# A change to a kernel

A Trainium2 kernel in raw Bass. Each change is traced through the code before it is run; then its result is given, and at the end why.

## The inputs

From the reference program:

~~~python
D_MODEL = 1024
BATCH = 1
SEQ = 512
DEPTH = 2
HEAD_DIM = 64
A_WIDTH = D_MODEL // 2
A_HEADS = A_WIDTH // HEAD_DIM
CHUNK = 128
B_WIDTH = D_MODEL // 2
CONV_WIDTH = 31
IN_WIDTH = 2 * A_WIDTH + 2 * B_WIDTH
ATTN_HEADS = D_MODEL // HEAD_DIM
DILATED_PATTERNS = ((128, 1), (512, 4), (2048, 16))
BLOCK = 128
ROPE_THETA = 10000.0
D_FF = 2816
FFN_CONV_WIDTH = 3
EPS = 1e-6
NEG = -1e30
NSA_Q_HEADS = 6
NSA_KV_HEADS = 2
NSA_HPG = NSA_Q_HEADS // NSA_KV_HEADS
NSA_WIDTH = NSA_Q_HEADS * HEAD_DIM
N_BRANCH = 3
NSA_KV_COLS = N_BRANCH * 2 * NSA_KV_HEADS * HEAD_DIM
CMP_BLOCK = 32
CMP_STRIDE = 16
CMP_HIDDEN = 64
SEL_BLOCK = 64
SEL_TOP_N = 16
WINDOW = 512
FORCE_SCORE = 1.0e4
GLA_HEADS = 6
GLA_DK = 32
GLA_DV = 64
GLA_WIDTH = GLA_HEADS * GLA_DV
GLA_GATE_RANK = 16
GLA_GATE_NORM = 16.0
GLA_CHUNK = 64
POOL_WINDOWS = (2, 4, 8, 16)
POOL_GROUPS = 4
POOL_GROUP = 64
POOL_WIDTH = POOL_GROUPS * POOL_GROUP
MIX_WIDTH = NSA_WIDTH + GLA_WIDTH + POOL_WIDTH
D_FF_2 = 4 * D_MODEL
def setup_inputs(seed=0):
    out = dict(first_inputs(seed))
    for name, value in second_inputs(seed + 1).items():
        if name != "x":
            out[name + "_2"] = value
    return out
def setup_inputs(seed=0):
    import zlib
    import numpy as np
    out = dict(_drawn_inputs(seed))
    spreads = {}
    factors = {'even_norm_g': 2.928,
     'even_b_in': 2.966,
     'even_v_ln_g': 8.0,
     'even_v_ln_b': 8.0,
     'even_b_s': 5.792,
     'even_conv_ln_g': 4.707,
     'even_conv_ln_b': 5.315,
     'odd_norm_g': 8.0,
     'ffn_norm_g': 2.909,
     'ffn_conv_b': 2.888,
     'cmp_pos_2': 22.687,
     'gla_b_gate_2': 8.0,
     'gla_norm_g_2': 23.32,
     'pool_scale_2': 22.406,
     'cmp_w1_2': 2.687}
    for name, (base, spread) in spreads.items():
        noise = np.random.default_rng([zlib.crc32(name.encode()), seed]).standard_normal(out[name].shape)
        drawn = base * np.exp(spread * noise) if base else spread * noise
        out[name] = jnp.asarray(drawn.astype(out[name].dtype))
    for name, factor in factors.items():
        out[name] = (out[name] * factor).astype(out[name].dtype)
    return out
~~~

## The kernel

This version passes the check below. Parts that the changes do not touch are left out, as marked.

~~~python
from contextlib import ExitStack
import numpy as np
import concourse.bass as bass
from concourse import mybir
F32 = mybir.dt.float32
F32R = mybir.dt.float32r
I32 = mybir.dt.int32
ALU = mybir.AluOpType
ACT = mybir.ActivationFunctionType
AX = mybir.AxisListType
P = 128
T = 512
TT = T // P
D = 1024
DC = D // P
# ... lines 16 to 30 left out
HD = 64
PAIRS = D // P
NSA_PAIRS = 3
# ... lines 34 to 58 left out
O_QKV = F_DOWN[0] + FC
O_OUT = O_QKV + 3 * PAIRS
F_UP[1] = O_OUT + DC
# ... lines 62 to 66 left out
OUTS = {"even": (E_OUT, 4, 4), "f0": (F_DOWN[0], 0, FC), "odd": (O_OUT, 0, PAIRS), "f1": (F_DOWN[1], 0, FC)}
# ... lines 68 to 93 left out
TABLES = [("identity", P), ("ones", P), ("eps", 2), ("pick", TT), ("swap2", P), ("cumulate", P), ("head_mean", P),
# ... lines 95 to 107 left out
UNIT0 = [PAIRS, PAIRS + 2 * NSA_PAIRS]
# ... lines 109 to 131 left out
def make_tables():
    t = {}
    i = np.arange(P)
    t["identity"] = np.eye(P)
# ... lines 136 to 140 left out
    for base in (0, HD):
# ... lines 142 to 166 left out
    last = CMP_STRIDE * np.arange(N_CMP)[None, None, :] + CMP_BLOCK - 1
# ... lines 168 to 176 left out
def program(nc, wstream, xt, vecs, tables, spatial_w, spatial_b, gate_w, pool_w, cmp_w1, cmp_w2, cmp_p, out):
    with ExitStack() as ctx:
# ... lines 179 to 182 left out
        PS = ctx.enter_context(nc.psum_tensor("PS", [P, 8, T], F32))
# ... lines 184 to 198 left out
        def tab(name):
            at, w = TAB_AT[name]
            return TAB[:, at:at + w]
# ... lines 202 to 225 left out
        with ExitStack() as odd:
# ... lines 227 to 229 left out
            OH = sb("OH", [P, PAIRS, T], F32R, scope=odd)
            OL = sb("OL", [P, PAIRS, T], F32R, scope=odd)
            VRAW = sb("VRAW", [P, T], scope=odd)
            QR = sb("QR", [P, T], scope=odd)
            KR = sb("KR", [P, T], scope=odd)
# ... lines 235 to 238 left out
            VT = sb("VT", [P, TT, P], scope=odd)
# ... lines 240 to 353 left out
        o_v = sem("o_v")
        o_cos = sem("o_cos")
# ... lines 356 to 358 left out
        o_turn = sem("o_turn")
        o_vt = sem("o_vt")
        o_hi = sem("o_hi")
        o_lo = sem("o_lo")
# ... lines 363 to 365 left out
        at_p = sem("at_p")
# ... lines 367 to 467 left out
        def _(pool):
# ... lines 469 to 477 left out
            def fold(dst, src, last, ready, at):
                for n in range(1, last + 1):
                    pool.wait_ge(ready, at + n + 1)
                    ins = pool.tensor_tensor(dst, src[:, 0, :] if n == 1 else dst, src[:, n, :], ALU.add)
                    if n < last:
                        pool.drain()
# ... lines 484 to 493 left out
            for l in range(DEPTH2):
# ... lines 495 to 502 left out
                for n in range(2):
                    pool.wait_ge(z_kept, Z_TILES * l + Z_PU[n] + 1)
                    if n:
                        pool.drain()
                    src, width = PU[:, n, :], 1
                    for dst in (PA, PD) if n == 0 else (PA, PD, PA, PD):
                        first = 2 * width - 1
                        pool.tensor_tensor(dst[:, first:], src[:, first:], src[:, first - width:POOL_PAD + T - width], ALU.add)
                        pool.drain()
                        src, width = dst, 2 * width
                    for half, win in ((0, PA), (1, PD)):
                        rows = slice(half * HD, (half + 1) * HD)
                        early = tab("inv_count")[rows, n * POOL_PAD:(n + 1) * POOL_PAD]
                        pool.tensor_tensor(win[rows, 0:POOL_PAD], win[rows, POOL_PAD:2 * POOL_PAD], early, ALU.mult)
                        pool.drain()
                        pool.tensor_scalar(win[rows, 2 * POOL_PAD:], win[rows, 2 * POOL_PAD:],
                                           tab("inv_window")[rows, n:n + 1], None, ALU.mult)
                        pool.drain()
# ... lines 521 to 529 left out
        def _(act):
            def split_hi(i, c, first=False):
                b = c % 2
                act.wait_ge(w_loaded[b], 16 * (i + c // 2 + 1))
                if not first:
                    act.wait_ge(tile_done, 2 * i + c - 1)
                act.activation(WH[:, b, :], RAW[:, b, :], ACT.Copy).then_inc(w_hi, 1)
# ... lines 537 to 540 left out
            def bring_root(nm):
                n = NORM[nm][1]
                act.activation(WARM[:, n:n + 1], tab("ones")[:, 0:1], ACT.Sqrt)
            def root(nm, bank, width):
                n = NORM[nm][1]
                eps = tab("eps")[:, 1:2] if nm.startswith("ln") else tab("eps")[:, 0:1]
# ... lines 547 to 549 left out
            def rows_hi(buf, base):
                for n in range(DC):
                    act.wait_ge(n_row, base + n + 1)
                    act.activation(HH[:, n, :], buf[:, n, :], ACT.Copy).then_inc(h_hi, 1)
# ... lines 554 to 564 left out
            split_hi(0, 0, first=True)
# ... lines 566 to 568 left out
            split_hi(0, 1, first=True)
            root("even", 2, D)
            def products(first, last):
                for k in range(first, last):
# ... lines 573 to 576 left out
                    else:
                        if k > RING:
                            act.wait_ge(e_tap, k - RING)
                        ins = act.activation(Y[:, RING_AT + k % RING, :], src, ACT.Copy, scale=w)
                    ins.then_inc(e_prod, 1)
            for j in range(HC):
                split_hi(0, 2 * j + 2)
                split_hi(0, 2 * j + 3)
                for k in range(j * DIAG // HC, (j + 1) * DIAG // HC):
                    ins = act.activation(TAPD[:, k, :], tab("identity"), ACT.Identity,
# ... lines 587 to 600 left out
            def y_high(n):
                act.wait_ge(e_y, n + 1)
                act.activation(HH[:, n, :], Y[:, n, :], ACT.Copy).then_inc(h_hi, 1)
            for j in range(HC):
                s = 2 * HC + j
                split_hi(0, s + 2)
# ... lines 607 to 611 left out
            split_hi(0, 14)
# ... lines 613 to 619 left out
            split_hi(0, 15)
# ... lines 621 to 623 left out
            split_hi(0, 16)
            gelu(14)
            products(28, TAPS)
            for t in range(TT):
                act.wait_ge(e_vt, t + 1)
                act.activation(VTOK[:, t, :], PS[:, TURN_BANK[t], :], ACT.Copy).then_inc(e_vtok, 1)
            split_hi(0, 17)
# ... lines 631 to 638 left out
            act.activation(RSTDV[:], PS[:, 7, :], ACT.Copy).then_inc(e_wide, 1)
            y_high(3)
            for n in range(HC):
                if n % 2 == 0:
                    split_hi(0, E_OUT + 2 + n // 2)
# ... lines 644 to 646 left out
                act.drain()
                act.activation(HH[:, HC + n, :], Y[:, HC + n, :], ACT.Copy).then_inc(h_hi, 1)
            split_hi(0, E_OUT + 4)
            act.wait_ge(r_loaded, 32)
            bring_root("f0")
            for j in range(4):
                split_hi(0, E_OUT + 5 + j)
# ... lines 654 to 661 left out
            def conv_ffn(l):
                base = F_UP[l] // 2
                cv = f"ffn_conv{l}"
                split_hi(base, 1)
# ... lines 666 to 675 left out
                def high(i):
                    act.wait_ge(f_mid, FC * l + i + 1)
                    act.activation(MH[:, bass.ds(i, 1), :], MID[:], ACT.Copy).then_inc(f_mhi, 1)
                split_hi(base, 2)
                last_tap(0, 0, first=True)
                split_hi(base, 3)
                last_tap(0, 1)
                gate(0)
                with act.Fori(1, FC) as i:
                    split_hi(base + i, 2)
                    last_tap(i, 0)
                    high(i - 1)
                    split_hi(base + i, 3)
# ... lines 689 to 693 left out
                for j in range(FC):
                    if j:
                        split_hi(0, F_DOWN[l] + j + 1)
# ... lines 697 to 710 left out
            def keep_pt(u, PT=PT):
                for part in range(2):
                    for e in range(2):
                        act.wait_ge(at_pt, 4 * u + 2 * part + e + 1)
                        act.activation(PT[:, e, TURNED_SBUF[part]], head_banks(e)[:, TURNED_PSUM[part]], ACT.Copy)\
                           .then_inc(at_ptc, 1)
            def moves(side, m, c):
                act.wait_ge(tile_done, O_QKV + 6 * m + c + 1)
                for head in range(0, P, HD):
                    for to, at in ((head, head + HD // 2), (head + HD // 2, head)):
                        ins = act.activation(RT[to:to + HD // 2, side, :], PS[at:at + HD // 2, c % 2, :], ACT.Copy)
                ins.then_inc(o_raw, 1)
            def keep_vt(j):
                act.wait_ge(o_turn, j + 1)
                act.activation(VT[:].rearrange("p (a b) c -> p a (b c)", a=2), PS[:, 4:8:3, T // 2:], ACT.Copy).then_inc(o_vt, 1)
            def high_q(j):
                act.wait_ge(o_rope, 2 * j + 2)
                for e in range(2):
                    own = slice(e * HD, (e + 1) * HD)
                    ins = act.activation(QS[own, e, :], QR[own, :], ACT.Copy, scale=-SCORE_SCALE)
                ins.then_inc(o_high, 1)
            def high_k(j):
                act.wait_ge(o_rope, 2 * j + 1)
                for e in range(2):
                    own, other = slice(e * HD, (e + 1) * HD), slice((1 - e) * HD, (2 - e) * HD)
                    act.activation(KS[own, e, :], KR[own, :], ACT.Copy)
                    ins = act.activation(KS[other, e, :], KR[own, :], ACT.Copy)
                ins.then_inc(o_high, 1)
            def heads_out(j):
                act.wait_ge(at_o, j + 1)
                act.activation(OH[:, bass.ds(j, 1), :], PS[:, 2, :], ACT.Copy).then_inc(o_hi, 1)
            base = O_QKV // 2
            split_hi(base, 1)
# ... lines 744 to 751 stand in the diff
            def pair_step(m, r, last=False):
                j = 2 * m + r
                c = 3 * r + 4
                moves(0, m, c - 1)
                exps(j)
                keep_vt(j)
                split_hi(base + 3 * m, c + 1)
                keep_pt(j)
                split_hi(base + 3 * m, c + 2)
                moves(1, m, c)
                if not last:
                    split_hi(base + 3 * m, c + 3)
                high_k(j + 1)
                high_q(j + 1)
                heads_out(j)
                if last:
                    split_hi(base + 3 * m, c + 3)
            with act.Fori(0, PAIRS // 2 - 1) as m:
                for r in range(2):
# ... lines 771 to 784 stand in the diff
            conv_ffn(1)
            split_hi(0, L_IN[0] + 1)
            root("final", 2, D)
            rows_hi(X, ROWS["final"])
            def layer_norm(nm, fill):
                bring_root(nm)
                squares(NB2, X, range(DC), n_cent, CENT[nm])
                root(nm, 3, D)
                bias = nm.replace("_", "_b")
                for n in range(DC):
                    act.wait_ge(n_row, ROWS[nm] + n + 1)
                    if fill is not None:
                        act.activation(HH[:, n, :], NB2[:, n, :], ACT.Identity, bias=vec(bias, n)).then_inc(h_hi, 1)
                    act.activation(X[:, n, :], NB2[:, n, :], ACT.Identity, bias=vec(bias, n)).then_inc(x_new, 1)
            def mix_layer(l):
                z0 = L_IN[l]
                def high_queries(jj):
                    act.wait_ge(r_done, 6 * l + 3 + jj)
                    act.wait_ge(*((g_ms, 3 * l + 1), (g_at, 3 * l + 3), (g_o, 3 * l + 3))[jj])
                    act.wait_ge(*((g_at, 3 * l + 2), (g_o, 3 * l + 2), (g_o, 3 * l + 3))[jj])
                    for e in range(2):
                        own = slice(e * HD, (e + 1) * HD)
                        ins = act.activation(ZS[own, Z_QS[jj][e], :], ZT[own, Z_Q[jj], :], ACT.Copy)
                    ins.then_inc(k_high, 1)
                def high_keys(b):
                    act.wait_ge(r_done, 6 * l + (2, 6)[b])
                    if b:
                        act.wait_ge(g_o, 3 * l + 3)
                    for e in range(2):
                        own = slice(e * HD, (e + 1) * HD)
                        ins = act.activation(keys_high(b, e, own), ZT[own, Z_KL[b], :], ACT.Copy)
                    ins.then_inc(k_own, 1)
                    act.wait_ge(k_own, 2 * l + b + 1)
                    for e in range(2):
                        own, other = slice(e * HD, (e + 1) * HD), slice((1 - e) * HD, (2 - e) * HD)
                        ins = act.activation(keys_high(b, e, other), keys_high(b, e, own).bitcast(F32), ACT.Copy)
                    ins.then_inc(k_high, 1)
                def hi(s):
                    split_hi(0, z0 + s)
                def take(s):
                    act.wait_ge(tile_done, z0 + s + 1)
                    ps = PS[:, z_bank(s), :]
                    if s == Z_GATE:
                        ins = act.activation(ZT[:, s, :], ps, ACT.Identity, bias=tab("bias_row"))
                    elif s in Z_PU:
                        act.wait_ge(m_zero, l + 1)
                        ins = act.activation(PU[:, Z_PU.index(s), POOL_PAD:], ps, ACT.Copy)
                    else:
                        ins = act.activation(ZT[:, s, :], ps, ACT.Copy, scale=-SCORE_SCALE if s in Z_Q else 1.0)
                    ins.then_inc(z_kept, 1)
                def gate_logs():
# ... lines 836 to 838 left out
                    act.drain()
                    act.activation(LS[:], LS[:], ACT.Exp, scale=-1.0)
                    act.drain()
# ... lines 842 to 846 left out
                def growth():
                    act.wait_ge(g_cum, l + 1)
                    act.activation(BC[:], PS[0:GK, 4:6, :], ACT.Copy, scale=1.0 / 16)
                    act.drain()
# ... lines 851 to 863 left out
                def keep_values(b):
                    act.wait_ge(v_turn, 2 * l + b + 1)
                    act.activation(VTS[:, b, :, :], PS[:, (3, 1)[b], :].rearrange("p (a b) -> p a b", a=TT), ACT.Copy)\
                       .then_inc(v_kept, 1)
                def keep_compressed():
                    act.wait_ge(c_kv, l + 1)
                    act.activation(KCS[:], PS[:, 5, 0:N_CMP], ACT.Copy)
                    act.wait_ge(m_zero, l + 1)
                    for i in range(TT):
                        ins = act.activation(VCS[CMP_ROW * i:CMP_ROW * i + N_CMP, i, :], PS[0:N_CMP, 6, 0:P], ACT.Copy)
# ... lines 874 to 877 left out
                def cmp_keep(jj):
                    act.wait_ge(c_t, NSA_PAIRS * l + jj + 1)
                    act.activation(PTC, PS[:, turned_bank(jj), 0:2 * P].rearrange("p (e t) -> p e t", e=2), ACT.Copy)\
# ... lines 881 to 885 left out
                def keep_gla_keys():
                    act.wait_ge(g_kt, l + 1)
                    view = KTOK[:].rearrange("p (a b) c -> p a (b c)", a=2)
                    act.activation(view[:, 0, :], PS[:, 4, 0:4 * GK], ACT.Copy)
                    act.activation(view[:, 1, :], PS[:, 7, 0:4 * GK], ACT.Copy).then_inc(g_ktok, 1)
                def keep_gla_values():
                    act.wait_ge(g_vt, l + 1)
                    for n in range(3):
                        ins = act.activation(GVTOK[:, :, n * P:(n + 1) * P],
                                             PS[:, 2 + n, :].rearrange("p (a b) -> p a b", a=TT), ACT.Copy)
                    ins.then_inc(g_vtok, 1)
                def gla_out(n):
                    act.wait_ge(g_o, 3 * l + n + 1)
                    act.activation(ZT[:, Z_GV + n, :], PS[:, 7, :], ACT.Copy)
                    act.activation(ZT[:, SQ[n], :], PS[:, 7, :], ACT.Square).then_inc(g_ok, 1)
                def gla_root(n):
                    act.wait_ge(g_ms, 3 * l + n + 1)
                    act.wait_ge(g_ki, l + 1)
                    act.activation(SD[n], PS[:, 4, :], ACT.Sqrt, bias=tab("eps")[:, 0:1]).then_inc(g_sd, 1)
                def bring_exp():
                    act.activation(WARM[:, 0:1], tab("ones")[:, 0:1], ACT.Exp)
# ... lines 907 to 909 left out
                def mix_high(c):
# ... lines 911 to 918 left out
                    act.activation(HH[:, c, :], mixed(c), ACT.Copy).then_inc(h_hi, 1)
# ... lines 920 to 1010 left out
            def square_ffn(l):
                for half in range(2):
                    up = L_IN[l] + Z_TILES + DC + half * 2 * F2H
                    done = F2C * l + F2H * half
                    with act.Fori(0, F2H // 2) as i:
                        for b in range(2):
                            act.wait_ge(tile_done, up + 2 * i + b + 1)
                            act.activation(RB[:, b, :], PS[:, b, :], ACT.Relu).then_inc(q_relu, 1)
                            split_hi(up // 2 + i, b + 2)
                            act.wait_ge(q_sq, done + 2 * i + b + 1)
                            act.activation(MH2[:, bass.ds(2 * i + b, 1), :], SB[:, b, :], ACT.Copy).then_inc(q_hi, 1)
                    last = l == DEPTH2 - 1 and half == 1
                    with act.Fori(1, F2H // 2 + (0 if last else 1)) as i:
                        for b in range(2):
                            split_hi((up + F2H) // 2 + i, b)
# ... lines 1026 to 1031 left out
        def _(pe):
            def project(i, c, bank=None):
                b = c % 2
                bank = b if bank is None else bank
                pe.wait_ge(w_lo, 2 * i + c + 1)
                for k in range(DC):
                    w = slice(k * P, (k + 1) * P)
                    pe.matmul(PS[:, bank, :], WH[:, b, w], HH[:, k, :], start=(k == 0), stop=False)
                    pe.matmul(PS[:, bank, :], WH[:, b, w], HL[:, k, :], start=False, stop=False)
                    last = pe.matmul(PS[:, bank, :], WL[:, b, w], HH[:, k, :], start=False, stop=(k == DC - 1))
                    if k == DC - 1:
                        last.then_inc(tile_done, 1)
# ... lines 1044 to 1056 left out
            def add_chunk(name, n, bank, high, low, ks=None):
                first, rows, count = OUTS[name]
                for k in range(count) if ks is None else ks:
                    slot, at = divmod(n * count + k, DC)
                    slot += first + rows
                    b, w = slot % 2, slice(at * P, (at + 1) * P)
                    pe.wait_ge(w_lo, slot + 1)
                    rh, rl = high[:, rows + k, :], low[:, rows + k, :]
                    pe.matmul(PS[:, bank, :], WH[:, b, w], rh, start=(rows + k == 0), stop=False)
                    pe.matmul(PS[:, bank, :], WH[:, b, w], rl, start=False, stop=False)
                    last = pe.matmul(PS[:, bank, :], WL[:, b, w], rh, start=False, stop=(k == count - 1))
                    if at == DC - 1:
                        last.then_inc(tile_done, 1)
                    elif k == count - 1:
                        last.then_inc(y_done, 1)
            def add_chunks(name, high, low, made, taken):
                for n in range(DC):
                    if n >= 4:
                        pe.wait_ge(x_ready, XR[taken] + n - 3)
                    if n == 0:
                        for k in range(OUTS[name][2]):
                            pe.wait_ge(made[0], made[1] + k + 1)
                            add_chunk(name, n, 4, high, low, (k,))
                    else:
                        add_chunk(name, n, 4 + n % 4, high, low)
            def sum_rows(buf, bank, waits, done):
                for q, (n, *wait) in enumerate(waits):
                    pe.wait_ge(*wait)
                    pe.matmul(PS[:, bank, :], tab("ones"), buf[:, n, :], start=(q == 0), stop=(q == len(waits) - 1))\
                      .then_inc(done, 1)
            def sum_squares(buf, n, bank, nm, final):
                pe.wait_ge(n_sq, NORM[nm][0] + n + 1)
                last = pe.matmul(PS[:, bank, :], tab("ones"), buf[:, n, :], start=(n == 0), stop=final)
                if final:
                    last.then_inc(n_sum, 1)
            def sum_folded(buf, nm):
                pe.wait_ge(n_part, PART[nm])
                pe.matmul(PS[:, 2, :], tab("ones"), buf[:, 0, :], start=True, stop=True).then_inc(n_sum, 1)
            def sum_last(bank, folded, buf, ready, at, nm, done):
                pe.wait_ge(n_part, PART[nm])
                pe.matmul(PS[:, bank, :], tab("ones"), folded, start=True, stop=False)
                pe.wait_ge(ready, at + DC)
                pe.matmul(PS[:, bank, :], tab("ones"), buf[:, DC - 1, :], start=False, stop=True).then_inc(done, 1)
            def sum_quarters(src, bank, ready, first, final):
                pe.wait_ge(*ready)
                for q in range(TT):
                    last = pe.matmul(PS[q * QUARTER:(q + 1) * QUARTER, bank, 0:P], tab("ones")[:, 0:QUARTER],
# ... lines 1104 to 1106 left out
            def widen(nm, bank):
                pe.wait_ge(n_inv, WIDE[nm])
                for q in range(TT):
                    pick = tab("pick")[:, q:q + 1].to_broadcast([P, P])
# ... lines 1111 to 1134 left out
            def tile(s):
                if s >= 2:
                    pe.wait_ge(e_z, s - 1)
                project(0, s)
# ... lines 1139 to 1159 left out
            for t in range(TT):
                for n in range(HC):
                    pe.wait_ge(e_vaff, n + 1)
                    last = pe.transpose(PS[:, TURN_BANK[t], n * P:(n + 1) * P], V[:, n, t * P:(t + 1) * P], tab("identity"))
# ... lines 1164 to 1182 left out
            for n in range(DC):
                if n == 0:
                    for k in range(4):
                        pe.wait_ge(h_lo, H_FILL["even_out"] + 4 + k + 1)
                        add_chunk("even", n, n, HH, HL, (k,))
                else:
                    add_chunk("even", n, n, HH, HL)
            def conv_ffn(l):
# ... lines 1191 to 1193 left out
                project(base, 1)
                with pe.Fori(1, FC) as i:
                    for b in range(2):
                        pe.wait_ge(f_z, 2 * FC * l + 2 * i + b - 1)
                        project(base + i, b)
# ... lines 1199 to 1214 left out
            def turn_p(u, PB=PB):
                for part, rows in enumerate(((2, 3), (0, 1))):
                    for e in range(2):
                        pe.wait_ge(at_p, 4 * u + 2 * part + e + 1)
                        for k, at in TURNED[part].items():
                            for i in rows:
                                if i >= k:
                                    last = pe.transpose(head_banks(e)[:, at:at + P],
                                                        PB[:, e, ROW_AT[i] + k * P:ROW_AT[i] + (k + 1) * P], tab("identity"))
                                    at += P
                        last.then_inc(at_pt, 1)
            def values(u, vt, PT=PT, bank=2):
                for part, rows in enumerate(((2, 3), (0, 1))):
                    pe.wait_ge(at_ptc, 4 * u + 2 * part + 2)
                    for k in TURNED[part]:
                        at = TURNED[part][k] - TURNED_PSUM[part].start + TURNED_SBUF[part].start
                        cols = slice(max(k, rows[0]) * P, (rows[1] + 1) * P)
                        for e in range(2):
                            last = pe.matmul(PS[e * HD:(e + 1) * HD, bank, cols], vt[:, k, e * HD:(e + 1) * HD],
                                             PT[:, e, at:at + cols.stop - cols.start], start=(part == 0 and k == 0),
                                             stop=(part == 1 and k == 1))
                last.then_inc(at_o, 1)
            base = O_QKV // 2
            def turn_v(j):
                pe.wait_ge(o_v, j + 1)
                for t in range(TT):
                    last = pe.transpose(PS[:, 4 + 3 * (t // 2), T // 2 + (t % 2) * P:T // 2 + (t % 2 + 1) * P],
                                        VRAW[:, t * P:(t + 1) * P], tab("identity"))
                last.then_inc(o_turn, 1)
            def pair_scores(j):
                def short(out, e, qs, ks, start):
                    own = slice(e * HD, (e + 1) * HD)
                    pe.matmul(out, QS[own, e, qs], KL[own, ks], start=start, stop=False)
                def full(out, e, qs, ks, stop):
                    return pe.matmul(out, QS[:, e, qs], KS[:, e, ks], start=False, stop=stop)
                pe.wait_ge(o_low, 2 * j + 2)
                scores(short, full, {})
# ... lines 1252 to 1259 stand in the diff
            pair_scores(0)
            def pair_step(m, r, last=False):
                j = 2 * m + r
                c = 3 * r + 4
                pe.wait_ge(o_v, j + 1)
                project(base + 3 * m, c)
                pe.wait_ge(o_vt, j + 1)
                turn_p(j)
                pe.wait_ge(o_cos, 2 * j + 3)
                project(base + 3 * m, c + 1)
                values(j, VT)
# ... lines 1271 to 1297 stand in the diff
            sum_quarters(NBF[:, 0, :], 2, (n_part, PART["final"]), True, False)
            sum_quarters(NBF[:, DC - 1, :], 2, (n_sq, NORM["final"][0] + DC), False, True)
            widen("final", 3)
            def layer_norm(nm):
                sum_last(0, MU[:], X, x_ready, XR[nm], nm, n_add)
                for n in range(DC):
                    sum_quarters(NB2[:, n, :], 3, (n_sq, NORM[nm][0] + n + 1), n == 0, n == DC - 1)
                widen(nm, 2)
            def mix_layer(l):
                z0 = L_IN[l]
                def tile(s):
                    if s >= 2:
                        kept(s - 1 if s >= Z_OG else s - 2)
                    if s in (Z_Q[2], Z_KW, Z_VW):
                        pe.wait_ge(r_done, 6 * l + 4 + s - Z_Q[2])
                    project(0, z0 + s, z_bank(s))
                def kept(s):
                    pe.wait_ge(z_kept, Z_TILES * l + s + 1)
                def gate_logits():
                    kept(Z_GATE)
                    for t in range(TT):
                        last = pe.transpose(PS[:, 6, t * P:(t + 1) * P], ZT[:, Z_GATE, t * P:(t + 1) * P], tab("identity"))
                    last.then_inc(g_gate, 1)
                    pe.wait_ge(m_loaded, M_LOADS * (l + 1))
                    for t in range(TT):
                        last = pe.matmul(PS[:, 2 + t // 2, (t % 2) * 2 * GK:(t % 2 + 1) * 2 * GK],
                                         ZT[0:RANK + 1, Z_GATE, t * P:(t + 1) * P], GW[:], start=True, stop=True)
                    last.then_inc(g_logit, 1)
                def cumulate():
                    pe.wait_ge(g_ls, l + 1)
                    for a in range(2):
                        for t in range(TT):
                            last = pe.matmul(PS[0:GK, 4 + a, t * P:(t + 1) * P], LS[:, t, a * GK:(a + 1) * GK], tab("cumulate"),
                                             start=True, stop=True)
                    last.then_inc(g_cum, 1)
                def swap(q):
# ... lines 1334 to 1336 left out
                    pe.matmul(PS[:, SWAPS[q][1], :], tab("swap2"), ZT[:, SWAPS[q][0], :], start=True, stop=True)\
# ... lines 1338 to 1346 left out
                def turn_values(b):
                    kept((Z_VS, Z_VW)[b])
                    for t in range(TT):
                        last = pe.transpose(PS[:, (3, 1)[b], t * P:(t + 1) * P], ZT[:, (Z_VS, Z_VW)[b], t * P:(t + 1) * P],
                                            tab("identity"))
# ... lines 1352 to 1371 left out
                def cmp_turn(jj):
                    pe.wait_ge(c_p, NSA_PAIRS * l + jj + 1)
                    for e in range(2):
                        last = pe.transpose(PS[:, turned_bank(jj), e * P:(e + 1) * P],
                                            PCB[:, e * TT:(e + 1) * TT, :].rearrange("p i n -> p (i n)"), tab("identity"))
# ... lines 1377 to 1401 left out
                def turn_gla_keys():
# ... lines 1403 to 1405 left out
                    for t in range(TT):
                        for a in range(2):
                            at = (t % 2) * 2 * GK + a * GK
                            last = pe.transpose(PS[:, 4 if t < 2 else 7, at:at + GK], GB[:, a, t * P:(t + 1) * P],
                                                tab("identity")[0:GK, 0:GK])
                    last.then_inc(g_kt, 1)
                def turn_gla_values():
# ... lines 1413 to 1415 left out
                    for n in range(3):
                        for t in range(TT):
                            last = pe.transpose(PS[:, 2 + n, t * P:(t + 1) * P], ZT[:, Z_GV + n, t * P:(t + 1) * P],
                                                tab("identity"))
# ... lines 1420 to 1465 left out
                def gla_squares(n):
# ... lines 1467 to 1469 left out
                    pe.matmul(PS[:, 4, :], tab("head_mean"), ZT[:, SQ[n], :], start=True, stop=True).then_inc(g_ms, 1)
# ... lines 1471 to 1558 left out
                for n in range(DC):
                    add_chunk(f"mix{l}", n, n, HH, HL)
            def square_ffn(l):
                for half in range(2):
                    up = L_IN[l] + Z_TILES + DC + half * 2 * F2H
                    done = F2C * l + F2H * half
                    if half:
                        for b in range(2):
                            pe.wait_ge(q_relu, done + b - 1)
                            project(up // 2, b)
                    else:
                        first_tiles(up // 2, H_FILL[f"up{l}"], 2)
                    with pe.Fori(1, F2H // 2) as i:
                        for b in range(2):
                            pe.wait_ge(q_relu, done + 2 * i + b - 1)
                            project(up // 2 + i, b)
# ... lines 1575 to 1581 left out
        def _(dve):
            def split_lo(i, c):
                b = c % 2
                dve.wait_ge(w_hi, 2 * i + c + 1)
                dve.tensor_tensor(WL[:, b, :], RAW[:, b, :], WH[:, b, :].bitcast(F32), ALU.subtract).then_inc(w_lo, 1)
# ... lines 1587 to 1591 left out
            def spread(nm, rstd=RSTD):
                dve.wait_ge(n_std, NORM[nm][1] + 1)
                dve.reciprocal(rstd[:], STD[:])
                dve.drain()
# ... lines 1596 to 1615 left out
            def add_chunk(name, n, scale=None):
                whole, count = CHUNK[name, n]
                dve.wait_ge(tile_done if whole else y_done, count)
                if scale is None:
                    ins = dve.tensor_tensor(X[:, n, :], X[:, n, :], PS[:, BANKS[name][n], :], ALU.add)
                else:
                    ins = dve.scalar_tensor_tensor(X[:, n, :], X[:, n, :], scale, PS[:, BANKS[name][n], :], ALU.mult, ALU.add)
                ins.then_inc(x_ready, 1)
            split_lo(0, 0)
# ... lines 1625 to 1627 left out
            split_lo(0, 1)
# ... lines 1629 to 1666 left out
            def step(s):
                normed(s)
                split_lo(0, s + 2)
            def mix_y(n):
# ... lines 1671 to 1674 left out
                dve.drain()
# ... lines 1676 to 1721 left out
            for n in range(HC):
                if n % 2 == 0:
                    split_lo(0, E_OUT + 2 + n // 2)
                low(Y, HC + n, H_FILL["even_out"])
            split_lo(0, E_OUT + 4)
            dve.wait_ge(r_loaded, 32)
            for j in range(4):
                split_lo(0, E_OUT + 5 + j)
                for n in ends("even", j):
                    add_chunk("even", n)
# ... lines 1732 to 1735 left out
            def conv_ffn(l):
                base = F_UP[l] // 2
                cv = f"ffn_conv{l}"
                split_lo(base, 1)
# ... lines 1740 to 1745 left out
                def taps(i, b):
                    w = VEC[:, bass.ds(VEC_AT[cv] + 8 * i + 4 * b, 4)]
                    dve.wait_ge(f_acc, 2 * FC * l + 2 * i + b + 1)
                    for back in (1, 2):
                        acc = ACCS[:, b, back:T]
                        ins = dve.scalar_tensor_tensor(acc, ZF[:, b, 0:T - back], w[:, 2 - back:3 - back], acc, ALU.mult, ALU.add)
                        if back == 1:
                            dve.drain()
# ... lines 1754 to 1764 left out
                for b in range(2):
                    normed(0, b, first=True)
                    split_lo(base, b + 2)
                    taps(0, b)
                def pair(i, first=False):
                    normed(i, 0)
                    split_lo(base + i, 2)
# ... lines 1772 to 1774 left out
                    split_lo(base + i, 3)
# ... lines 1776 to 1782 left out
                for j in range(FC):
                    if j:
                        split_lo(0, F_DOWN[l] + j + 1)
                    for n in ends(f"f{l}", j):
                        add_chunk(f"f{l}", n)
# ... lines 1788 to 1790 left out
            def maxima(u, mask, PB=PB, NEGMAX=NEGMAX, SUM=SUM):
                for q, i in enumerate(ROW_ORDER):
                    for e in range(2):
# ... lines 1794 to 1798 left out
                        dve.tensor_tensor_reduce(PB[:, e, row], head_banks(e)[:, row], tab(mask)[:, T - w:T], 1.0, 3.0e38,
                                                 ALU.add, ALU.min, NEGMAX[:, 4 * e + i:4 * e + i + 1]).then_inc(at_max, 1)
            def divide(u, gates=None, PB=PB, SUM=SUM, RCP=RCP):
                for part, rows in enumerate((slice(2, 4), slice(0, 2))):
# ... lines 1803 to 1805 left out
                    dve.drain()
                    if gates is not None:
                        dve.tensor_tensor(share, share, gates(rows), ALU.mult)
                        dve.drain()
# ... lines 1810 to 1815 left out
            def rope(dst, side, j, c):
                rope_cos(dst, side, j, c)
                rope_sin(dst, side)
            def rope_cos(dst, side, j, c):
                dve.wait_ge(o_raw, 2 * j + side + 1)
                dve.tensor_tensor(dst, PS[:, c % 2, :], COSR, ALU.mult).then_inc(o_cos, 1)
            def rope_sin(dst, side):
                dve.tensor_tensor(RT[:, side, :], RT[:, side, :], SINR, ALU.mult)
                dve.drain()
                dve.tensor_tensor(dst, dst, RT[:, side, :], ALU.add).then_inc(o_rope, 1)
            def low_q(j):
                dve.wait_ge(o_high, 2 * j + 2)
                for e in range(2):
                    own, other = slice(e * HD, (e + 1) * HD), slice((1 - e) * HD, (2 - e) * HD)
                    ins = dve.scalar_tensor_tensor(QS[other, e, :], QR[own, :], -SCORE_SCALE, QS[own, e, :].bitcast(F32),
                                                   ALU.mult, ALU.subtract)
                ins.then_inc(o_low, 1)
            def low_k(j):
                dve.wait_ge(o_high, 2 * j + 1)
                for e in range(2):
                    own = slice(e * HD, (e + 1) * HD)
                    ins = dve.tensor_tensor(KL[own, :], KR[own, :], KS[own, e, :].bitcast(F32), ALU.subtract)
                ins.then_inc(o_low, 1)
            def normed_v(m, c, b):
                dve.wait_ge(tile_done, O_QKV + 6 * m + c + 1)
                dve.tensor_tensor(VRAW[:], PS[:, b, :], RSTD[:], ALU.mult).then_inc(o_v, 1)
            def heads_low(j):
                dve.wait_ge(o_hi, j + 1)
                dve.tensor_tensor(OL[:, bass.ds(j, 1), :], PS[:, 2, :], OH[:, bass.ds(j, 1), :].bitcast(F32), ALU.subtract)\
                   .then_inc(o_lo, 1)
            split_lo(base, 1)
# ... lines 1847 to 1860 stand in the diff
                c = 3 * r + 4
                maxima(j, "dilated")
                rope_cos(KR[:], 0, j + 1, c - 1)
                divide(j)
                split_lo(base + 3 * m, c + 1)
                rope_sin(KR[:], 0)
                split_lo(base + 3 * m, c + 2)
# ... lines 1868 to 1879 stand in the diff
                    pair_step(m, r)
            pair_step(PAIRS // 2 - 1, 0, True)
            maxima(PAIRS - 1, "dilated")
# ... lines 1883 to 1891 stand in the diff
            spread_wide("final")
            rows(X, X, "final_norm_g", H_FILL["in0"])
            def layer_norm(nm, fill, slot=None):
                dve.wait_ge(n_add, ADD[nm])
                for n in range(DC):
                    dve.scalar_tensor_tensor(X[:, n, :], PS[:, 0, :], -1.0 / D, X[:, n, :], ALU.mult, ALU.add).then_inc(n_cent, 1)
                if slot:
                    split_lo(0, slot)
                spread_wide(nm)
                gain, bias = nm.replace("_", "_g"), nm.replace("_", "_b")
                for n in range(DC + 1):
                    if n < DC:
                        dve.scalar_tensor_tensor(NB2[:, n, :], X[:, n, :], vec(gain, n), PS[:, 2, :], ALU.mult, ALU.mult)\
                           .then_inc(n_row, 1)
                    if n and fill is not None:
                        dve.wait_ge(h_hi, fill + n)
                        dve.scalar_tensor_tensor(HL[:, n - 1, :], NB2[:, n - 1, :], vec(bias, n - 1), HH[:, n - 1, :].bitcast(F32),
                                                 ALU.add, ALU.subtract).then_inc(h_lo, 1)
            def mix_layer(l):
                z0 = L_IN[l]
                def lo(s):
                    split_lo(0, z0 + s)
                def kept(s):
                    dve.wait_ge(z_kept, Z_TILES * l + s + 1)
                def gate_logs():
                    dve.wait_ge(g_soft, l + 1)
                    ls = LS[:].rearrange("p (a b) c -> p a (b c)", a=2)
                    dve.scalar_tensor_tensor(ls, PS[:, 2:4, 0:4 * GK], 0.0, ls, ALU.min, ALU.subtract).then_inc(g_ls, 1)
                def chunked(x):
                    return x.rearrange("p a (c t) -> p a c t", t=GLA_CHUNK)
# ... lines 1922 to 1940 left out
                def turn(q):
                    dve.wait_ge(r_swap, 6 * l + q + 1)
                    z = ZT[:, SWAPS[q][0], :]
                    dve.tensor_tensor(z, z, tab("cos2"), ALU.mult)
                    dve.tensor_tensor(MU[:], PS[:, SWAPS[q][1], :], tab("sin2"), ALU.mult)
                    dve.drain()
                    dve.tensor_tensor(z, z, MU[:], ALU.add).then_inc(r_done, 1)
                    dve.drain()
# ... lines 1949 to 1976 left out
                def cmp_soft(jj):
# ... lines 1978 to 1981 left out
                    for e in range(2):
                        ins = dve.tensor_tensor(PC[:, e * TT:(e + 1) * TT, :],
                                                PS[:, (4, 7)[e], 0:TT * N_CMP].rearrange("p (i n) -> p i n", n=N_CMP),
                                                tab("cmp_mask").rearrange("p (i n) -> p i n", n=N_CMP), ALU.add)
                    ins.then_inc(c_sm, 1)
                    dve.drain()
                    dve.tensor_reduce(CM[:], PC, AX.X, ALU.min)
                    dve.drain()
                    dve.tensor_scalar(CM[:], CM[:], 1.0e20, None, ALU.min)
                    dve.drain()
# ... lines 1992 to 1995 left out
                def cmp_divide(jj):
# ... lines 1997 to 1999 left out
                    dve.drain()
                    dve.tensor_scalar(CS[:], CS[:], 1.0e-30, None, ALU.max)
                    dve.drain()
                    dve.reciprocal(CS[:], CS[:])
                    dve.drain()
# ... lines 2005 to 2007 left out
                    dve.drain()
                    share = CS[:].rearrange("p (q n) -> p q n", n=1).to_broadcast([P, 8, N_CMP])
                    dve.tensor_tensor(PC, PC, share, ALU.mult).then_inc(c_p, 1)
                def cmp_add(jj):
# ... lines 2012 to 2014 left out
                    dve.drain()
                def unit(k, slot=None):
# ... lines 2017 to 2020 left out
                    if slot:
                        lo(slot)
                def unit_add(k):
# ... lines 2024 to 2031 left out
                    dve.drain()
                def states():
                    dve.wait_ge(g_ds, l + 1)
                    for c in range(GLA_CHUNKS - 1):
# ... lines 2036 to 2042 left out
                        if c < GLA_CHUNKS - 2:
                            dve.drain()
                    ins.then_inc(g_st, 1)
                def mask_within(n):
# ... lines 2047 to 2050 left out
                    mask = tab("gla_mask").bitcast(I32).rearrange("p (a t) -> p a t", a=1).to_broadcast([P, TT, P])
# ... lines 2052 to 2055 left out
                def gla_scale(n):
                    o = ZT[:, Z_GV + n, :]
                    dve.scalar_tensor_tensor(o, o, vec(f"gla_norm_g{l}", n), RSTD[:], ALU.mult, ALU.mult)
                    dve.drain()
                def gla_invert(n):
                    dve.wait_ge(g_sd, 3 * l + n + 1)
                    dve.reciprocal(RSTD[:], SD[n])
                    dve.drain()
# ... lines 2064 to 2074 left out
                lo(2)
                lo(3)
                lo(4)
# ... lines 2078 to 2080 left out
                lo(5)
                blocks(1)
                lo(6)
                from_end()
                lo(7)
                lo(8)
                decay_keys()
                lo(9)
                decay_queries()
                inverse_keys()
                lo(10)
                lo(11)
                pool_scale(0)
                pool_scale(1)
                lo(12)
                lo(13)
                mask_within(0)
                states()
                lo(14)
                mask_within(1)
                turn(1)
                lo(15)
# ... lines 2103 to 2105 left out
                lo(16)
                low_queries(0)
                turn(3)
                unit(0, 17)
                low_queries(1)
                turn(4)
                unit_add(0)
                cmp_soft(0)
                unit(1, 18)
                low_queries(2)
                cmp_divide(0)
                turn(5)
                unit_add(1)
                cmp_soft(1)
                unit(2, 19)
                low_keys(1)
                cmp_divide(1)
                cmp_add(0)
                unit_add(2)
                cmp_soft(2)
                unit(3, 20)
                cmp_divide(2)
                cmp_add(1)
                unit_add(3)
                unit(4, 21)
                unit_add(4)
                unit(5, 22)
                mix_low(0)
                cmp_add(2)
                unit_add(5)
                for c in range(1, 4):
                    mix_low(c)
# ... lines 2138 to 2145 stand in the diff
                lo(Z_TILES + 5)
                for j in range(3):
                    lo(Z_TILES + 6 + j)
                    for n in ends(f"mix{l}", j):
                        add_chunk(f"mix{l}", n, ALPHA)
            def square_ffn(l):
                for half in range(2):
                    up = L_IN[l] + Z_TILES + DC + half * 2 * F2H
                    done = F2C * l + F2H * half
                    with dve.Fori(0, F2H // 2) as i:
                        for b in range(2):
                            dve.wait_ge(q_relu, done + 2 * i + b + 1)
                            dve.tensor_tensor(SB[:, b, :], RB[:, b, :], RB[:, b, :], ALU.mult).then_inc(q_sq, 1)
                            split_lo(up // 2 + i, b + 2)
                            dve.wait_ge(q_hi, done + 2 * i + b + 1)
                            dve.tensor_tensor(ML2[:, bass.ds(2 * i + b, 1), :], SB[:, b, :],
                                              MH2[:, bass.ds(2 * i + b, 1), :].bitcast(F32), ALU.subtract).then_inc(q_lo, 1)
                    last = l == DEPTH2 - 1 and half == 1
                    for j in range(F2H):
                        if j and not (last and j == F2H - 1):
                            split_lo(0, up + F2H + j + 1)
                        for n in ends(f"down{l}{half}", j):
                            add_chunk(f"down{l}{half}", n, None if half else ALPHA)
                    if not half:
                        split_lo(0, up + 2 * F2H + 1)
            for l in range(DEPTH2):
                mix_layer(l)
                layer_norm(f"ln1_{l}", H_FILL[f"up{l}"], L_IN[l] + Z_TILES + DC + 1)
                square_ffn(l)
                if l < DEPTH2 - 1:
# ... lines 2176 to 2187 left out
def lay_out(a):
# ... lines 2189 to 2194 left out
        both = np.stack([up[:, :FF].reshape(D, FC, P), up[:, FF:].reshape(D, FC, P)], 2).reshape(D, 2 * FF)
        return [_by_columns(both), _by_chunks(a["ffn_w_down"][l])]
    stream += ffn(0)
    qkv = a["odd_w_qkv"][0].reshape(D, 3, PAIRS, P)[:, [1, 0, 2]].transpose(0, 2, 1, 3).reshape(D, 3 * D)
    stream += [_by_columns(qkv), _by_chunks(a["odd_w_o"][0])]
    stream += ffn(1)
    for l in range(DEPTH2):
# ... lines 2202 to 2207 left out
        heads = q.reshape(D, 2, NSA_PAIRS, HD).transpose(0, 2, 1, 3).reshape(D, -1)
        threes = [np.concatenate([g[:, n * GK:(n + 1) * GK], none[:, :P - GK]], 1) for g in (gk, gq) for n in range(2)]
        head = [heads[:, n * P:(n + 1) * P] for n in range(NSA_PAIRS)]
# ... lines 2211 to 2263 left out
~~~

## The check

Each version is built for the chip and then run in the instruction-level simulator with its race detector on. The run must end, and the outputs must be finite and agree with the reference within bounds. A version can fail by a data race, a semaphore race, a deadlock, NaN or inf, wrong values, a read of memory that it has not written, or a refusal by the build. The simulator fills memory that was never written with NaN and refuses most reads of bytes that still belong to an earlier tile.

## Change 1, to the kernel above

~~~diff
--- before.py
+++ after.py
@@ -744,8 +744,8 @@
             moves(0, 0, 0)
             root("odd", 2, D)
             split_hi(base, 2)
+            split_hi(base, 3)
             moves(1, 0, 1)
-            split_hi(base, 3)
             high_k(0)
             high_q(0)
             split_hi(base, 4)
@@ -771,14 +771,13 @@
                     pair_step(m, r)
             pair_step(PAIRS // 2 - 1, 0, True)
             exps(PAIRS - 1)
-            act.wait_ge(o_turn, PAIRS)
-            act.activation(VT[:], PS[:, 1, :].rearrange("p (a b) -> p a b", a=TT), ACT.Copy).then_inc(o_vt, 1)
+            keep_vt(PAIRS - 1)
             keep_pt(PAIRS - 1)
             heads_out(PAIRS - 1)
             bring_root("f1")
             for n in range(DC):
-                if n:
-                    split_hi(0, O_OUT + n + 1)
+                if n < DC - 1:
+                    split_hi(0, O_OUT + n + 2)
                 new_x("f1", n)
                 high_scaled(n, "ffn_norm_g1")
                 square(NBF, n)
@@ -1252,8 +1251,7 @@
             first_tiles(base, H_FILL["odd"], 1)
             sum_folded(NBO, "odd")
             project(base, 1)
-            pe.wait_ge(o_cos, 1)
-            project(base, 2)
+            project(base, 2, 3)
             pe.wait_ge(o_cos, 2)
             project(base, 3)
             turn_v(0)
@@ -1271,27 +1269,26 @@
                 if not last:
                     pe.wait_ge(o_cos, 2 * j + 4)
                     project(base + 3 * m, c + 2)
-                    turn_v(j + 1)
+                turn_v(j + 1)
+                if last:
+                    pe.wait_ge(o_cos, 2 * PAIRS)
+                    pe.wait_ge(o_lo, PAIRS - 2)
+                    add_chunk("odd", 0, 0, OH, OL, range(0, 5))
                 pe.wait_ge(o_lo, j + 1)
                 pair_scores(j + 1)
             with pe.Fori(0, PAIRS // 2 - 1) as m:
                 for r in range(2):
                     pair_step(m, r)
             pair_step(PAIRS // 2 - 1, 0, True)
-            heads = range(PAIRS - 1)
-            pe.wait_ge(o_cos, 2 * PAIRS)
-            add_chunk("odd", 0, 0, OH, OL, heads)
-            pe.wait_ge(o_v, PAIRS)
-            for t in range(TT):
-                last = pe.transpose(PS[:, 1, t * P:(t + 1) * P], VRAW[:, t * P:(t + 1) * P], tab("identity"))
-            last.then_inc(o_turn, 1)
+            add_chunk("odd", 0, 0, OH, OL, (5, 6))
+            add_chunk("odd", 1, 1, OH, OL, range(0, 5))
             turn_p(PAIRS - 1)
             pe.wait_ge(o_vt, PAIRS)
             values(PAIRS - 1, VT)
-            add_chunk("odd", 1, 1, OH, OL, heads[:5])
+            add_chunk("odd", 1, 1, OH, OL, (5, 6))
             pe.wait_ge(o_lo, PAIRS)
             add_chunk("odd", 0, 0, OH, OL, (PAIRS - 1,))
-            add_chunk("odd", 1, 1, OH, OL, range(5, PAIRS))
+            add_chunk("odd", 1, 1, OH, OL, (PAIRS - 1,))
             for n, bank in zip(range(2, DC), (4, 5, 6, 7, 3, 2)):
                 add_chunk("odd", n, bank, OH, OL)
             conv_ffn(1)
@@ -1847,14 +1844,17 @@
             split_lo(base, 2)
             spread("odd")
             dve.tensor_tensor(COSR, tab("cos"), RSTD[:], ALU.mult)
+            dve.drain()
+            rope_cos(KR[:], 0, 0, 0)
+            rope_cos(QR[:], 1, 0, 1)
+            split_lo(base, 3)
             dve.tensor_tensor(SINR, tab("sin"), RSTD[:], ALU.mult)
             dve.drain()
-            rope(KR[:], 0, 0, 0)
-            rope(QR[:], 1, 0, 1)
-            split_lo(base, 3)
+            rope_sin(KR[:], 0)
+            rope_sin(QR[:], 1)
+            normed_v(0, 2, 3)
             low_k(0)
             low_q(0)
-            normed_v(0, 2, 0)
             split_lo(base, 4)
             def pair_step(m, r, last=False):
                 j = 2 * m + r
@@ -1868,12 +1868,11 @@
                 rope(QR[:], 1, j + 1, c)
                 if not last:
                     split_lo(base + 3 * m, c + 3)
-                    normed_v(m, c + 1, (c + 1) % 2)
+                normed_v(m, c + 1, (c + 1) % 2)
                 low_k(j + 1)
                 low_q(j + 1)
                 heads_low(j)
                 if last:
-                    normed_v(m, c + 1, (c + 1) % 2)
                     split_lo(base + 3 * m, c + 3)
             with dve.Fori(0, PAIRS // 2 - 1) as m:
                 for r in range(2):
@@ -1883,9 +1882,9 @@
             divide(PAIRS - 1)
             heads_low(PAIRS - 1)
             for n in range(DC):
-                if n:
-                    split_lo(0, O_OUT + n + 1)
                 add_chunk("odd", n)
+                if n < DC - 1:
+                    split_lo(0, O_OUT + n + 2)
                 low_scaled(n, "ffn_norm_g1", H_FILL["f1"])
             conv_ffn(1)
             split_lo(0, L_IN[0] + 1)
@@ -2138,8 +2137,8 @@
                 lo(23)
                 mix_low(4)
                 for n in range(3):
+                    lo(24 + n)
                     gla_invert(n)
-                    lo(24 + n)
                     gla_scale(n)
                     gla_gate(n)
                     mix_low(5 + n)
~~~

### Trace

1. The hunks, in order.
 - ACT prologue: `split_hi(base, 3)` moves before `moves(1, 0, 1)` (WH[1], RT, bank 1).
 - ACT tail: the copy of V from bank 1 becomes `keep_vt(PAIRS - 1)`, which reads banks 4 and 7, upper halves. The output splits become `O_OUT + n + 2` for n < 7.
 - PE prologue: `project(base, 2, 3)` goes to bank 3, and the wait on o_cos 1 goes.
 - PE tail: `turn_v(j + 1)` also runs in the last step. Output chunks 0 and 1 (banks 0, 1) are cut into other ranges. The bank 1 transpose goes.
 - DVE prologue: cos before sin, `normed_v(0, 2, 3)` earlier.
 - DVE last step: `normed_v` comes before `low_k`.
 - DVE tail: `add_chunk` comes before `split_lo`, with slot n + 2.
 - DVE mix layer: `lo(24 + n)` comes before `gla_invert(n)`.

2. ACT prologue. Does moving `split_hi(base, 3)` stall anything? It waits `tile_done, 2 * i + c - 1` = O_QKV + 2, and `moves(1, 0, 1)` waits O_QKV + 1 + 1, the same value. Tile 1 needs w_lo 2*base+2, which DVE gives in `split_lo(base, 1)` before the region. WH[1] is then free, since tile 1 has finished. No cycle.

3. PE prologue, bank 3. Who else uses it? `first_tiles` waits for the odd rows, which DVE and ACT produce after their f0 work in program order, so earlier readers are past. The next writer is the score region. `turn_v(0)` waits `o_v, 1`, raised by `normed_v(0, 2, 3)`, and stands before `pair_scores(0)`. Tile 2 needs w_lo 2*base+3 from `split_lo(base, 2)`, issued before `spread`. Tile 3 to bank 1 waits o_cos 2, after both the ACT move (through o_raw 2) and the cos read. Tile 4 to bank 0 follows that same wait. The bank is ordered on both sides.

4. DVE prologue. COSR is written, then the added `dve.drain()`, then `rope_cos(KR[:], 0, 0, 0)` waits o_raw 1 and the Q one waits o_raw 2. `split_lo(base, 3)` waits w_hi, which ACT gives before `moves(1, 0, 1)`. SINR is drained before `rope_sin`, and KR and QR lie behind that drain as well. The final o_rope count is 2, as `high_q(0)` wants. `normed_v` waits tile_done O_QKV + 3, which does not depend on o_high. This closes.

5. Last pair step, m = 3, r = 0, j = 6, c = 4. PE: project c = 5 into bank 1 after o_cos 15, `values(6)`, then `turn_v(7)` waits o_v 8. DVE reaches `normed_v(3, 5, 1)` after `rope(QR...)`, which needs tile 22. No wait loops back to PE. VRAW: its old reader `turn_v(6)` precedes tile 23 on PE, and the Trainium skill's TensorE page says matmuls complete in program order, so tile_done covers it. `turn_v(7)` follows `values(6)`, which waited for every at_ptc of unit 6, so the turned copies have left banks 4 and 7.

6. Output chunk 0 on bank 0. o_cos 16 frees the bank; o_lo ≥ 6 covers OH/OL rows 0 to 4; rows 5 and 6 come after `o_lo, j + 1` = 7. Start falls on k = 0 and stop on k = 7, each once. Slot O_OUT needs w_lo O_OUT + 1, from `split_lo(base + 9, 6)`. Chunk 1 on bank 1 follows o_v 8 and uses slot O_OUT + 1, split after `heads_low(6)`. Its k ranges 0-4, 5-6, 7 are complete.

7. The V turn of unit 7. In the loop the PE order is `pe.wait_ge(o_vt, j + 1)` then `turn_p(j)`. In the tail it is `turn_p(PAIRS - 1)` then `pe.wait_ge(o_vt, PAIRS)`. With V in bank 1 this order separated banks. Now `keep_vt` reads `PS[:, 4:8:3, T // 2:]`, banks 4 and 7, all partitions. Does `turn_p(7)` write those banks?

8. Count of turned tiles per head: part 0, rows 2 and 3, has k = 0, 1, 2 with two tiles each and k = 3 with one, 7 tiles; part 1, rows 0 and 1, has 2 + 1 = 3. That is 10 tiles of 128 columns, 20 for both heads. Part 1 has no wait for part 0's copy, so the regions cannot be shared. Banks 0 and 1 hold output sums at that moment. Banks 2, 3, 5 and 6 hold only 16 tiles. At least four tiles therefore lie in bank 4 or 7. The definitions of `head_banks` and TURNED are left out, but the count does not need them.

9. Is there another order between ACT's `keep_vt(7)` and PE's `turn_p(7)`? `turn_p` waits at_p 29 to 32, from DVE's `divide(7)`, which depends on `exps(7)`. On ACT `keep_vt(7)` comes after `exps(7)`, so at_p 32 says nothing about its finish. The chunk calls before `turn_p` wait w_lo up to O_OUT + 2, whose ACT split is in the last pair step, before `exps(7)`. o_lo 7 is older too. o_vt 8 covers the read, and it is waited on after the writes.

10. Could it be harmless because different columns are touched? The skill's PSUM page says a TensorE write and a ScalarE read in one bank and quadrant collide whichever columns they touch. The bank conflict stands: a PE write into bank 4 or 7 is unordered with the ACT read there.

11. Output tails. ACT n = 0 splits O_OUT + 2 after tile_done O_OUT + 1, given by chunk 0's k = 7. n = 6 splits O_OUT + 8 = F_UP[1], so the slot set 2 to 8 is unchanged. DVE's `add_chunk("odd", 0)` waits on the same tile, so this order has no cycle.

12. `lo(24 + n)` before `gla_invert(n)`: the matching ACT order of `hi` and `gla_root` is left out, so this place cannot be decided from the printed lines; RSTD use itself is unchanged.

13. Weighing: steps 2 to 6 and 11 are ordered by counts. The one fault is `turn_p(7)` running ahead of the o_vt wait, met at the end of the odd layer on every build. The data would often still come out right in time, but nothing orders the two accesses, so the forecast is a reported race on PSUM bank 4 or 7.

Verdict before the run: it fails with a data race (chance of passing: 12 in 100).

### Result

The version failed with a data race.

~~~text
PsumBankConflict: PSUM bank conflict (core 0): PE WRITE(PS) and the earlier Activation READ(PS) both use PSUM bank 4, partitions 0-31, and nothing orders them: the earlier instruction is Activation instruction #574 and engine PE is only synchronized with Activation instructions through #573.
Prior Instruction I-1282 : ACT Activation wait:S[o_turn]>=8 out=[dt.float32@VT_set:[[512, 128], [1, 512]]] in=[dt.float32@PS_set+2304:[[4096, 128], [1536, 2], [1, 256]], 0, 1, 0] func=ActivationFunctionType.Copy  update:S[o_vt]++1
Current Instruction I-5209 :  PE Matmult wait:S[at_p]>=31 out=[dt.float32@PS_set+2048:[[4096, 128], [1, 128]]] in=[dt.float32@TAB_set:[[4005, 128], [1, 128]], dt.float32@PB_set+896:[[2560, 128], [1, 128]]] start_tensor_calc=True stop_tensor_calc=True is_transpose=True tile_size=(128, 128) tile_position=(0, 0) 
~~~

## Trying a fix

Steps 7 to 10 found this. ACT #574, waiting o_turn 8, is `keep_vt(7)` reading banks 4 and 7; the PE transpose, waiting at_p 31, is part 1 of `turn_p(7)`. PE knows ACT only through #573. The o_vt 8 wait must precede `turn_p(PAIRS - 1)`, as in the loop.

~~~diff
--- before.py
+++ after.py
@@ -1283,6 +1283,6 @@
             add_chunk("odd", 0, 0, OH, OL, (5, 6))
             add_chunk("odd", 1, 1, OH, OL, range(0, 5))
+            pe.wait_ge(o_vt, PAIRS)
             turn_p(PAIRS - 1)
-            pe.wait_ge(o_vt, PAIRS)
             values(PAIRS - 1, VT)
             add_chunk("odd", 1, 1, OH, OL, (5, 6))
~~~

o_vt 8 is raised by the read that the message names, so all of `turn_p(7)` then follows it. No cycle appears: `keep_vt(7)` needs o_turn 8, issued earlier on PE, and `exps(7)`, whose scores are also earlier. No count changes. The remaining risk is a second fault behind this one, chiefly the moved `lo(24 + n)`, whose ACT order is left out. The printed counts elsewhere close, so a pass is likely. Chance of passing: 87 in 100.

The patched version passed the check.

The run confirms that waiting for o_vt 8 before `turn_p(7)` orders the reported accesses; the patched version was not run on a chip. It cures the fault and keeps the change, giving up the overlap of the V copy with the turns of P. Moving `keep_vt(PAIRS - 1)` before `exps(PAIRS - 1)` on ACT is not shown to be a cure. PE raises o_turn 8 before `pair_scores(PAIRS - 1)`, so o_turn 8 alone would not keep the copy apart from any score written to bank 4 or 7. The bodies of `scores` and `exps` are left out. No run tested the `lo(24 + n)` hunk alone.

## Why change 1 failed

The deciding rule is on the PSUM page of the Trainium skill: two engines may not touch one bank and quadrant at once, even at disjoint columns. In the first kernel the last V went through bank 1, which `turn_p` leaves alone, and output chunk 1 entered that bank after the o_vt wait. By that page an overlap on a chip raises PSUM_COLLISION, and the colliding read mostly gets wrong data; this was not run on a chip.

The trace in hindsight. Steps 7 to 10 decided it and hold. The count in step 8 forces a write into bank 4 or 7; the message shows one in bank 4 and does not rule out bank 7.

The definitions of `head_banks` and `TURNED` and most of the body of `divide` are left out; step 8 avoided the first two by counting, and step 9 took the at_p source from the visible call order. Step 12 stayed open on left-out ACT lines; the patched version keeps that `lo(24 + n)` order, so the check accepts it. Step 3 rested partly on unprinted uses of bank 3, and the patched version keeps that too.

To carry over. When a copy's source moves to another PSUM bank, check that something orders the copy before the next write by another engine into the same quadrants of the new bank, even at other columns. Here that is the wait on the copy's semaphore.
